# Rescheduling the first FFN's interleaved down-projection steps and adaLN gate columns over the Strassen unit loop

A Trainium2 kernel in Tile, reviewed for correctness before it was run.

## The reference

~~~python
import math
import jax
import jax.numpy as jnp
from jax import lax
import numpy as np
D_MODEL = 1024
BATCH = 1
SEQ = 512
DEPTH = 1
CTX_LEN = 256
GRID_W = 64
EPS = 1e-6
N_MOD = 9
D_FF = 2816
GLA_HEADS = 4
GLA_DK = D_MODEL // 8
GLA_DV = D_MODEL // 4
GLA_RANK = 16
GLA_TAU = 16.0
GLA_CHUNK = 64
DIFF_HEADS = 8
DIFF_DH = D_MODEL // 16
Q_BLOCK = 128
ROPE_BASE = 10000.0
GLA_QK = GLA_HEADS * GLA_DK
GLA_V = GLA_HEADS * GLA_DV
DIFF_QK = DIFF_HEADS * 2 * DIFF_DH
DIFF_V = DIFF_HEADS * 2 * DIFF_DH
IN_SPLITS = (GLA_QK, GLA_QK, GLA_V, GLA_V, 2 * GLA_RANK, DIFF_QK, DIFF_QK, DIFF_V, 2 * D_MODEL)
IN_COLS = 2 * GLA_QK + 2 * GLA_V + 2 * GLA_RANK + 2 * DIFF_QK + DIFF_V + 2 * D_MODEL
kernel_name = 'hybrid_gla_diffattn_macaron_dit'
def _rmsnorm(x, g):
    xf = x.astype(jnp.float32)
    y = xf * lax.rsqrt(jnp.mean(xf * xf, axis=-1, keepdims=True) + EPS)
    return (y * g.astype(jnp.float32)).astype(x.dtype)
def _modnorm(h, g, shift, scale):
    return _rmsnorm(h, g) * (1.0 + scale) + shift
def _swiglu(h, w1, w3, w2):
    return (jax.nn.silu(h @ w1) * (h @ w3)) @ w2
def _split_cols(p):
    idx = np.cumsum(IN_SPLITS)[:-1].tolist()
    return jnp.split(p, idx, axis=-1)
def _axial_rope(t, row, col):
    half = DIFF_DH // 2
    quarter = half // 2
    inv = ROPE_BASE ** (-np.arange(quarter, dtype=np.float32) / quarter)
    def rot(u, pos):
        ang = pos.astype(jnp.float32)[:, None] * inv[None, :]
        cos = jnp.cos(ang)[None, :, None, None, :].astype(u.dtype)
        sin = jnp.sin(ang)[None, :, None, None, :].astype(u.dtype)
        u1, u2 = u[..., :quarter], u[..., quarter:]
        return jnp.concatenate([u1 * cos - u2 * sin, u2 * cos + u1 * sin], axis=-1)
    return jnp.concatenate([rot(t[..., :half], row), rot(t[..., half:], col)], axis=-1)
def _gla_scan(q, k, v, logf, s0):
    b_, L, h, _ = q.shape
    dv = v.shape[-1]
    n = L // GLA_CHUNK
    def chunks(t):
        return t.astype(jnp.float32).reshape(b_, n, GLA_CHUNK, h, t.shape[-1]).transpose(1, 0, 3, 2, 4)
    tril = jnp.tril(jnp.ones((GLA_CHUNK, GLA_CHUNK), dtype=bool))[:, :, None]
    def step(state, inp):
        qc, kc, vc, gc = inp
        cum = jnp.cumsum(gc, axis=2)
        o_inter = jnp.einsum('bhtd,bhde->bhte', qc * jnp.exp(cum), state)
        rel = jnp.where(tril, cum[:, :, :, None, :] - cum[:, :, None, :, :], -jnp.inf)
        attn = jnp.einsum('bhtd,bhsd,bhtsd->bhts', qc, kc, jnp.exp(rel))
        o_intra = jnp.einsum('bhts,bhse->bhte', attn, vc)
        last = cum[:, :, -1:, :]
        new_state = (jnp.exp(last[:, :, 0, :])[..., None] * state
                     + jnp.einsum('bhsd,bhse->bhde', kc * jnp.exp(last - cum), vc))
        return new_state, o_inter + o_intra
    state, o = lax.scan(step, s0, (chunks(q), chunks(k), chunks(v), chunks(logf)))
    o = o.transpose(1, 0, 3, 2, 4).reshape(b_, L, h, dv)
    return o, state
def _gla_direction(q, k, v, lr, w2, bias, s0, reverse):
    logf = jax.nn.log_sigmoid((lr @ w2 + bias).astype(jnp.float32)) / GLA_TAU
    logf = logf.reshape(q.shape)
    if reverse:
        q, k, v, logf = jnp.flip(q, 1), jnp.flip(k, 1), jnp.flip(v, 1), jnp.flip(logf, 1)
    o, s = _gla_scan(q, k, v, logf, s0)
    if reverse:
        o = jnp.flip(o, 1)
    return o.astype(v.dtype), s
def _gla_heads(q, k, v, L):
    b_ = q.shape[0]
    return (q.reshape(b_, L, GLA_HEADS, GLA_DK) * (GLA_DK ** -0.5),
            k.reshape(b_, L, GLA_HEADS, GLA_DK),
            v.reshape(b_, L, GLA_HEADS, GLA_DV))
def _gla_head_out(o, gate, norm_g, w_branch):
    b_, L = o.shape[:2]
    y = _rmsnorm(o, norm_g.reshape(GLA_HEADS, GLA_DV)).reshape(b_, L, GLA_V)
    return (y * jax.nn.silu(gate)) @ w_branch
def _diff_block(q, k, v, lam):
    s = jnp.einsum('bqhcd,bkhcd->bhcqk', q, k).astype(jnp.float32) * (DIFF_DH ** -0.5)
    p = jax.nn.softmax(s, axis=-1)
    a = p[:, :, 0] - lam * p[:, :, 1]
    return jnp.einsum('bhqk,bkhe->bqhe', a.astype(v.dtype), v)
def _diff_latent(q, k, v, lam):
    b_, L = q.shape[:2]
    nb = L // Q_BLOCK
    qb = q.reshape((b_, nb, Q_BLOCK) + q.shape[2:]).swapaxes(0, 1)
    o = lax.map(lambda qq: _diff_block(qq, k, v, lam), qb)
    return o.swapaxes(0, 1).reshape((b_, L) + o.shape[3:])
def _diff_head_out(o, norm_g, lam_init, w_branch):
    b_, L = o.shape[:2]
    y = _rmsnorm(o, norm_g.reshape(DIFF_HEADS, 2 * DIFF_DH)).reshape(b_, L, DIFF_V)
    return (y * (1.0 - lam_init)) @ w_branch
def setup_inputs(seed: int = 0) -> dict:
    key = jax.random.key(seed)
    ks = jax.random.split(key, 30)
    f32 = jnp.float32
    def nrm(k, shape, scale):
        return jax.random.normal(k, shape, f32) * scale
    def gain(k, shape):
        return 1.0 + 0.02 * jax.random.normal(k, shape, f32)
    L = DEPTH
    return {
        'x': nrm(ks[0], (BATCH, SEQ, D_MODEL), 1.0),
        'c': nrm(ks[1], (BATCH, D_MODEL), 1.0),
        'ctx': nrm(ks[2], (BATCH, CTX_LEN, D_MODEL), 1.0),
        'c_ctx': nrm(ks[3], (D_MODEL,), 1.0),
        'w_ada': nrm(ks[4], (L, D_MODEL, N_MOD * D_MODEL), 0.5 * D_MODEL ** -0.5),
        'b_ada': nrm(ks[5], (L, N_MOD * D_MODEL), 0.02),
        'ffn1_norm': gain(ks[6], (L, D_MODEL)),
        'ffn1_w1': nrm(ks[7], (L, D_MODEL, D_FF), D_MODEL ** -0.5),
        'ffn1_w3': nrm(ks[8], (L, D_MODEL, D_FF), D_MODEL ** -0.5),
        'ffn1_w2': nrm(ks[9], (L, D_FF, D_MODEL), D_FF ** -0.5),
        'mix_norm': gain(ks[10], (L, D_MODEL)),
        'w_in': nrm(ks[11], (L, D_MODEL, IN_COLS), D_MODEL ** -0.5),
        'gla_gate_w2': nrm(ks[12], (L, 2, GLA_RANK, GLA_QK), GLA_RANK ** -0.5),
        'gla_gate_b': nrm(ks[13], (L, 2, GLA_QK), 0.1),
        'gla_out_norm': gain(ks[14], (L, GLA_V)),
        'diff_lambda': nrm(ks[15], (L, 4, DIFF_DH), 0.1),
        'diff_out_norm': gain(ks[16], (L, DIFF_V)),
        'w_branch_gla': nrm(ks[17], (L, GLA_V, D_MODEL), GLA_V ** -0.5),
        'w_branch_diff': nrm(ks[18], (L, DIFF_V, D_MODEL), DIFF_V ** -0.5),
        'w_out': nrm(ks[19], (L, D_MODEL, D_MODEL), D_MODEL ** -0.5),
        'ffn2_norm': gain(ks[20], (L, D_MODEL)),
        'ffn2_w1': nrm(ks[21], (L, D_MODEL, D_FF), D_MODEL ** -0.5),
        'ffn2_w3': nrm(ks[22], (L, D_MODEL, D_FF), D_MODEL ** -0.5),
        'ffn2_w2': nrm(ks[23], (L, D_FF, D_MODEL), D_FF ** -0.5),
        'final_norm': gain(ks[24], (D_MODEL,)),
    }
def reference(x, c, ctx, c_ctx, w_ada, b_ada, ffn1_norm, ffn1_w1, ffn1_w3, ffn1_w2, mix_norm, w_in,
              gla_gate_w2, gla_gate_b, gla_out_norm, diff_lambda, diff_out_norm, w_branch_gla,
              w_branch_diff, w_out, ffn2_norm, ffn2_w1, ffn2_w3, ffn2_w2, final_norm):
    b_, seq, _ = x.shape
    n_ctx = ctx.shape[1]
    rows = seq // GRID_W
    t = jnp.arange(rows * GRID_W, dtype=jnp.int32)
    t_row, t_col = t // GRID_W, t % GRID_W
    s0 = jnp.zeros((b_, GLA_HEADS, GLA_DK, GLA_DV), jnp.float32)
    xl, xc = x, ctx
    for i in range(DEPTH):
        last = i == DEPTH - 1
        lam_init = 0.8 - 0.6 * math.exp(-0.3 * i)
        ml = jnp.split((jax.nn.silu(c) @ w_ada[i] + b_ada[i])[:, None, :], N_MOD, axis=-1)
        mc = jnp.split((jax.nn.silu(c_ctx) @ w_ada[i] + b_ada[i])[None, None, :], N_MOD, axis=-1)
        xl = xl + 0.5 * ml[2] * _swiglu(_modnorm(xl, ffn1_norm[i], ml[0], ml[1]), ffn1_w1[i], ffn1_w3[i], ffn1_w2[i])
        xc = xc + 0.5 * mc[2] * _swiglu(_modnorm(xc, ffn1_norm[i], mc[0], mc[1]), ffn1_w1[i], ffn1_w3[i], ffn1_w2[i])
        gq_l, gk_l, gv_l, gg_l, lr_l, dq_l, dk_l, dv_l, mg_l = _split_cols(
            _modnorm(xl, mix_norm[i], ml[3], ml[4]) @ w_in[i])
        gq_c, gk_c, gv_c, gg_c, lr_c, dq_c, dk_c, dv_c, mg_c = _split_cols(
            _modnorm(xc, mix_norm[i], mc[3], mc[4]) @ w_in[i])
        gq_c, gk_c, gv_c = _gla_heads(gq_c, gk_c, gv_c, n_ctx)
        gq_l, gk_l, gv_l = _gla_heads(gq_l, gk_l, gv_l, seq)
        oc_f, sc_f = _gla_direction(gq_c, gk_c, gv_c, lr_c[..., :GLA_RANK], gla_gate_w2[i, 0], gla_gate_b[i, 0], s0, False)
        oc_b, sc_b = _gla_direction(gq_c, gk_c, gv_c, lr_c[..., GLA_RANK:], gla_gate_w2[i, 1], gla_gate_b[i, 1], s0, True)
        ol_f, _ = _gla_direction(gq_l, gk_l, gv_l, lr_l[..., :GLA_RANK], gla_gate_w2[i, 0], gla_gate_b[i, 0], sc_f, False)
        ol_b, _ = _gla_direction(gq_l, gk_l, gv_l, lr_l[..., GLA_RANK:], gla_gate_w2[i, 1], gla_gate_b[i, 1], sc_b, True)
        y_gla_l = _gla_head_out(ol_f + ol_b, gg_l, gla_out_norm[i], w_branch_gla[i])
        lam = (jnp.exp(jnp.sum(diff_lambda[i, 0] * diff_lambda[i, 1]))
               - jnp.exp(jnp.sum(diff_lambda[i, 2] * diff_lambda[i, 3])) + lam_init)
        dq_l = _axial_rope(dq_l.reshape(b_, seq, DIFF_HEADS, 2, DIFF_DH), t_row, t_col)
        dk_l = _axial_rope(dk_l.reshape(b_, seq, DIFF_HEADS, 2, DIFF_DH), t_row, t_col)
        dv_l = dv_l.reshape(b_, seq, DIFF_HEADS, 2 * DIFF_DH)
        dk_c = dk_c.reshape(b_, n_ctx, DIFF_HEADS, 2, DIFF_DH)
        dv_c = dv_c.reshape(b_, n_ctx, DIFF_HEADS, 2 * DIFF_DH)
        k_all = jnp.concatenate([dk_c, dk_l], axis=1)
        v_all = jnp.concatenate([dv_c, dv_l], axis=1)
        y_diff_l = _diff_head_out(_diff_latent(dq_l, k_all, v_all, lam), diff_out_norm[i], lam_init, w_branch_diff[i])
        ga_l, gb_l = jnp.split(jax.nn.sigmoid(mg_l), 2, axis=-1)
        xl = xl + ml[5] * ((ga_l * y_gla_l + gb_l * y_diff_l) @ w_out[i])
        if not last:
            y_gla_c = _gla_head_out(oc_f + oc_b, gg_c, gla_out_norm[i], w_branch_gla[i])
            od_c = _diff_block(dq_c.reshape(b_, n_ctx, DIFF_HEADS, 2, DIFF_DH), dk_c, dv_c, lam)
            y_diff_c = _diff_head_out(od_c, diff_out_norm[i], lam_init, w_branch_diff[i])
            ga_c, gb_c = jnp.split(jax.nn.sigmoid(mg_c), 2, axis=-1)
            xc = xc + mc[5] * ((ga_c * y_gla_c + gb_c * y_diff_c) @ w_out[i])
            xc = xc + 0.5 * mc[8] * _swiglu(_modnorm(xc, ffn2_norm[i], mc[6], mc[7]), ffn2_w1[i], ffn2_w3[i], ffn2_w2[i])
        xl = xl + 0.5 * ml[8] * _swiglu(_modnorm(xl, ffn2_norm[i], ml[6], ml[7]), ffn2_w1[i], ffn2_w3[i], ffn2_w2[i])
    return _rmsnorm(xl, final_norm)
_drawn_inputs = setup_inputs
def setup_inputs(seed=0):
    import zlib
    import numpy as np
    out = dict(_drawn_inputs(seed))
    spreads = {}
    factors = {'ffn1_norm': 8.0,
     'mix_norm': 8.0,
     'gla_gate_w2': 2.75,
     'gla_gate_b': 8.0,
     'gla_out_norm': 25.507,
     'diff_lambda': 4.778,
     'diff_out_norm': 64.0,
     'ffn2_norm': 33.562,
     'final_norm': 8.032}
    for name, (base, spread) in spreads.items():
        noise = np.random.default_rng([zlib.crc32(name.encode()), seed]).standard_normal(out[name].shape)
        drawn = base * np.exp(spread * noise) if base else spread * noise
        out[name] = jnp.asarray(drawn.astype(out[name].dtype))
    for name, factor in factors.items():
        out[name] = (out[name] * factor).astype(out[name].dtype)
    return out
~~~

## The kernel before

This version read memory that it had not written, or went out of bounds:

~~~text
RuntimeError: Attempt to read data for sbuf tensor gate_80 (id: 11) accessed memory that's uninitialized
~~~

Parts that the change does not touch are left out, as marked.

~~~python
import math
from contextlib import ExitStack
import numpy as np
import concourse.bass as bass
import concourse.tile as tile
from concourse import mybir
from concourse.masks import make_identity
F32 = mybir.dt.float32
F32R = mybir.dt.float32r
I32 = mybir.dt.int32
U8 = mybir.dt.uint8
AF = mybir.ActivationFunctionType
ALU = mybir.AluOpType
AX = mybir.AxisListType
PSUM = bass.MemoryType.PSUM
DRAM = bass.MemoryType.DRAM
P = 128
D = 1024
KT = D // P
TL = 512
TC = 256
T = TL + TC
FF = 2816
NF = FF // P
CHUNKS = [(0, 6), (6, 6), (12, 5), (17, 5)]
CHUNKS1 = [(f, 2) for f in range(0, 18, 2)] + [(18, 4)]
TH, LH, CH = T // 2, TL // 2, TC // 2
EPS = 1e-6
GH = 4
DH = 8
NL = 7
CK = 128
NCK = TL // CK
CW = CK + 1
PW = NCK * CW + TC + 1
C0 = NCK * CW
WPRI = 30
RB, WB = 2, 3
NH = 5
HN = TL // 2
HF = [(0, HN), (HN, HN)]
LAM_INIT = 0.8 - 0.6 * math.exp(-0.3 * 0)
V_BADA = 0
V_FFN1 = 72
V_MIX = 80
V_FFN2 = 88
V_FIN = 96
V_GLA = 104
V_DIFF = 112
V_GB = 120
VW = 128
def layer(tc, a, out, dump=None, stop=None):
    nc = tc.nc
    V, S, G, PE, SY = nc.vector, nc.scalar, nc.gpsimd, nc.tensor, nc.sync
    es = ExitStack()
    def pool(name, bufs=1, **kw):
        return es.enter_context(tc.tile_pool(name=name, bufs=bufs, **kw))
# ... lines 58 to 62 left out
    def big(nm):
        return ps.tile([P, 1024], F32, tag="big", name=nm, bufs=2)
    def sm(nm):
        return ps.tile([P, 512], F32, tag="sm", name=nm, bufs=2)
    def gm(nm):
        return ps.tile([P, 512], F32, tag="gm", name=nm, bufs=2)
# ... lines 69 to 72 left out
    def dbg(name, ap):
        if dump is not None and name in dump:
            SY.dma_start(dump[name], ap)
    ident = cst.tile([P, P], F32, name="ident")
    make_identity(nc, ident)
    ones = cst.tile([P, P], F32, name="ones")
    V.memset(ones, 1.0)
    vec = cst.tile([P, VW], F32, name="vec")
    SY.dma_start(vec, a["vecs"])
    mods = cst.tile([P, 72, 2], F32, name="mods")
    modA = cst.tile([P, 5, KT], F32, name="modA")
    loaded = [None]
    def wload(src, w=1024, eng=None, hold=None):
        pl, n, wt = (*hold, w) if hold else (wp, WB, 1024)
        raw = wp.tile([P, 1024], F32, tag="raw", name=u("raw"), bufs=RB)
        hi = pl.tile([P, wt], F32R, tag="whi", name=u("whi"), bufs=n)
        lo = pl.tile([P, wt], F32R, tag="wlo", name=u("wlo"), bufs=n)
# ... lines 90 to 99 left out
    def ada_dot(pool_, junk, sc, j, which):
        w = pool_.tile([P, D], F32, tag="adaw", name=u("adaw"), bufs=2)
# ... lines 102 to 115 left out
    def newton(pool_, y, v, shp, tag):
        t = pool_.tile(shp, F32, tag=tag + "t", name=u("nt"))
# ... lines 118 to 123 left out
    class Rms:
        def __init__(self, pool_, n):
            self.p, self.n, self.c = pool_, n, 0
            self.acc = pool_.tile([P, n], F32, tag="acc", name=u("acc"), bufs=2)
        def square(self):
# ... lines 129 to 131 left out
            self.sq = self.p.tile([P, self.n], F32, tag="sq", name=u("sq"), bufs=2)
# ... lines 133 to 146 left out
        def scale(self, start=None):
            nt = self.n // P
            pv = sm(u("pv"))
            with tc.issue_after(start) if start else ExitStack():
                for t in range(nt):
                    for i, q in enumerate((self.acc, self.sq)):
                        PE.matmul(pv[:, t:t + 1], q[:, t * P:(t + 1) * P], ones[:, 0:1], start=i == 0, stop=i == 1)
            v = self.p.tile([P, nt], F32, tag="rv", name=u("v"), bufs=2)
            y = self.p.tile([P, nt], F32, tag="ry", name=u("y"), bufs=2)
# ... lines 156 to 158 left out
        def finish(self, R, start=None, after=None):
            if not callable(R):
                R = lambda t, R=R: R[:, t * P:(t + 1) * P]
            nt = self.n // P
            y = self.scale(start)
            with tc.issue_after(after()) if after else ExitStack():
                for t in range(nt):
                    dg = self.p.tile([P, P], F32, tag="dg", name=u("dg"), bufs=3)
# ... lines 167 to 169 left out
    def mod_h(pool_, x_, R, k, m, i, ai, hh, hl):
        n = x_.shape[-1]
        h = pool_.tile([P, n], F32, tag="h", name=u("h"), bufs=2)
# ... lines 173 to 183 left out
    def lat_parts():
        return [hp.tile([P, KT, TL], F32R, tag=t, name=u(t)) for t in ("hH", "hL")]
    def new_h():
        return Parts(lat_parts(), hp.tile([P, 2, KT, TC], F32R, tag="hC", name=u("hC")))
# ... lines 188 to 197 left out
    class Ffn:
# ... lines 199 to 202 left out
        def psum(self):
            t = big(u("h13"))
            v = [t[:, :TL], t[:, TL:]]
            return v, [(lambda o0, n, q=q: q[:, o0:o0 + n]) for q in v]
        def up(self, f):
            pts, ds = self.psum()
# ... lines 209 to 213 left out
        def act(self, f, pts):
            fp, parts = self.fp, [(0, self.tot)] if f < NF - 1 else HF
            s, g = [fp.tile([P, self.tot], F32, tag=t, name=u(t), bufs=2) for t in ("s", "g")]
            gh, gl = [fp.tile([P, self.tot], F32R, tag=t, name=u(t), bufs=8) for t in ("gh", "gl")]
# ... lines 218 to 239 left out
        def run(self, first, parts, extra=None):
            prev = None
            for f0, nf in CHUNKS:
                for j in range(nf):
                    if f0 + j >= first:
                        self.up(f0 + j)
                    mark = self.mark
                    if j == 0 and prev is not None:
                        for m in range(KT):
                            mark = self.down(*prev, m, parts(m))
                    if extra is not None:
                        with tc.issue_after(mark):
                            extra(f0 + j)
                prev = (f0, nf)
    gate = cst.tile([P, 4, KT], F32, name="gate")
    xs1, th_es, xt_es = ExitStack(), ExitStack(), ExitStack()
    thp = th_es.enter_context(tc.tile_pool(name="thp", bufs=1, side="right"))
    xT = xt_es.enter_context(tc.tile_pool(name="xtp", bufs=1, side="right")).tile([P, KT, 2, TH], F32, name="xT")
    QN = 4 * TH
    homes = [hp.tile([P, KT * TL], F32R, tag=t, name=u(t)) for t in ("hH", "hL", "hC")]
    def quads(t):
        return [t[:, i * QN:(i + 1) * QN].rearrange("p (k n) -> p k n", k=4) for i in range(2)]
    B = {q: quads(t) for q, t in zip((0, 2, 3), homes)}
    B[1] = [thp.tile([P, 4, TH], F32R, tag="s", name=u("b1"), bufs=2) for _ in range(2)]
    spare = [t[:, 2 * QN:] for t in homes]
    xs = dr.tile([P, KT, 2, TH], F32, name="xs")
    w13 = a["f1w13"]
    HT = [(0, TH), (TH, TH)]
    h1 = Parts(B)
    h1.at = lambda i, k, o0, n: B[k // 4 * 2 + o0 // TH][i][:, k % 4, :]
    def psum2():
        t = [big(u("h13")) for _ in range(2)]
        return t, [(lambda o0, n, q=q: q[:, o0 // TH * 512:o0 // TH * 512 + TH]) for q in t]
    with tc.tile_pool(name="st", bufs=1) as sp_:
        scT = sp_.tile([P, KT, 32], F32, name="scT")
# ... lines 275 to 285 left out
        R = gm(u("R")), gm(u("R"))
        ars = {}
        def ada_sum(k):
            aw = sp_.tile([P, KT, 256], F32, tag="aw", name=u("aw"), bufs=5)
# ... lines 290 to 297 left out
            ars[k] = sp_.tile([P, 256], F32, tag="ar", name=u("ar"), bufs=3)
            S.activation(ars[k], pa[:, :256], AF.Copy)
            return mm.ins
        def ada_mods(k):
# ... lines 302 to 304 left out
            mt = sp_.tile([P, 2, 2], F32, tag="mt", name=u("mt"), bufs=3)
# ... lines 306 to 316 left out
        def tok(k):
            for i, (x_, R_) in enumerate(((xlat[:, k], R[0]), (xctx[:, k], R[1][:, :TC]))):
                V.scalar_tensor_tensor(x_, x_, modA[:, i, k:k + 1], halves(R_), op0=ALU.mult, op1=ALU.mult)
                S.activation(x_, x_, AF.Identity, bias=mods[:, k, i:i + 1])
            for t in range(2):
                hh, hl = (h1.at(i, k, t * TH, TH) for i in range(2))
                S.activation(hh, xT[:, k, t], AF.Copy)
                V.tensor_tensor(hl, xT[:, k, t], hh.bitcast(F32), op=ALU.subtract)
        with tc.issue_after(r1.finish(lambda t: R[t // 4][:, (t % 4) * P:(t % 4 + 1) * P], after=ahead)):
            ada_mods(1)
            mark = ada_sum(2)
# ... lines 328 to 338 left out
    rg = ffn_es.enter_context(tc.tile_pool(name="ring", bufs=1))
    sf = sf_es.enter_context(tc.tile_pool(name="sf", bufs=1))
# ... lines 341 to 347 left out
    def sums():
        return sf.tile([P, D], F32, tag="Y", name=u("Y"), bufs=1)
    ring = {}
    def new_g(f):
        ring[f] = tuple(rg.tile([P, 2, TH], F32R, tag=t, name=u(t), bufs=4) for t in ("gh", "gl"))
# ... lines 353 to 358 left out
    Tq = [[pl.tile([P, 4, TH], F32R, tag=f"T{q}", name=u("T")) for pl in (thp, sf)] for q in range(4)]
# ... lines 360 to 376 left out
    adp = ada_es.enter_context(tc.tile_pool(name="adp", bufs=1, side="right"))
    sr = ada_es.enter_context(tc.tile_pool(name="sr", bufs=1, side="right"))
    sc = adp.tile([P, 2, D], F32, name="sc")
# ... lines 380 to 382 left out
    pairs, ones_ = list(range(16, 40)), list(range(40, 72))
    def more_ada():
        if pairs:
            for j in pairs[:2]:
                ada_dot(adp, sums, sc, j, (0, 1))
                if j < 24:
                    G.tensor_scalar(mods[:, j, :], mods[:, j, :], vec[:, V_BADA + j:V_BADA + j + 1], None,
                                    op0=ALU.add)
                    G.tensor_scalar(gate[:, 0:2, j - 16], mods[:, j, :], 0.5, None, op0=ALU.mult)
            del pairs[:2]
        else:
            for j in ones_[:4]:
                ada_dot(adp, sums, sc, j, (0,))
            del ones_[:4]
    def split_w(raw, hi, lo):
        S.activation(hi, raw, AF.Copy)
        V.tensor_tensor(lo, raw, hi.bitcast(F32), op=ALU.subtract)
        return hi, lo
    def ring_w(raw):
        return split_w(raw, *(wp.tile([P, 1024], F32R, tag=t, name=u(t), bufs=WB) for t in ("whi", "wlo")))
    def prep(p, i):
        X = wp.tile([P, 1024], F32, tag="raw", name=u("raw"), bufs=RB)
        L = sf.tile([P, 1024], F32, tag="L", name=u("L"), bufs=1)
        A = sf.tile([P, 512], F32, tag="A", name=u("A"), bufs=1)
        Y = sums()
# ... lines 408 to 423 left out
            ks = slice(c0 + k * P, c0 + (k + 1) * P)
            hi, lo = w[0][:, ks], w[1][:, ks]
            bh, bl = op[0][:, k, :], op[1][:, k, :]
            PE.matmul(dst, lo, bh, start=first and k == 0, stop=False, skip_group_check=True)
            PE.matmul(dst, hi, bl, start=False, stop=False, skip_group_check=True)
            mm = PE.matmul(dst, hi, bh, start=False, stop=k == 3, skip_group_check=True)
        return mm.ins
    ss = {}
    def small(tag):
        return sr.tile([P, TH], F32, tag=tag, name=u(tag), bufs=1)
    def unit(p, i, w, fills, nxt):
        t = big(u("st"))
        pa, pf, pe = t[:, :TH], t[:, 512:512 + TH], sm(u("pe"))[:, :TH]
        X, Y = w[0], w[1]
        def out(q, c, neg, add=None, psum=None):
            f, h = 2 * p + q // 2, q % 2
            sq = s[:, q, :]
            if i == 0:
                if psum is None:
                    V.tensor_tensor(sq, c, add, op=ALU.add)
                return S.activation(sq, sq if psum is None else psum, AF.Silu, scale=-1.0 if neg else 1.0)
            if psum is None:
                V.tensor_tensor(c, c, add, op=ALU.add)
            src = c if psum is None else psum
            if neg:
                V.scalar_tensor_tensor(sq, src, -1.0, sq, op0=ALU.mult, op1=ALU.mult)
            else:
                V.tensor_tensor(sq, sq, src, op=ALU.mult)
            gh, gl = (g[:, h, :] for g in ring[f])
            S.activation(gh, sq, AF.Copy)
            V.tensor_tensor(gl, sq, gh.bitcast(F32), op=ALU.subtract)
        if i == 0:
            s = ss[p] = thp.tile([P, 4, TH], F32, tag="s", name=u("s"), bufs=2)
            new_g(2 * p)
            new_g(2 * p + 1)
        s = ss[p]
        L, S4 = late(w)
        prod(pa, X, 0, B[0], True)
        c1 = small("c1")
        S.activation(c1, pa, AF.Copy)
        prod(pf, X, 512, Tq[0], True)
        prod(pa, Y, 0, Tq[3], False)
        c2 = small("c2")
        S.activation(c2, pa, AF.Copy)
        for f in fills[:2]:
            f()
        if not fills:
            prod(pe, L, 0, B[2], True)
            out(0, c1, False, pe)
        prod(pa, Y, 512, Tq[1], False)
        c3 = small("c3")
        S.activation(c3, pa, AF.Copy)
        for f in fills[2:]:
            f()
        nw = prep(*nxt) if nxt else None
        out(3, c3, True, pf)
        more_ada()
        prod(pa, L, 512, Tq[2], False)
        out(2, None, True, psum=pa)
        if fills:
            prod(pe, L, 0, B[2], True)
            out(0, c1, False, pe)
        prod(pf, S4, 0, B[3], True)
        out(1, c2, False, pf)
        return nw
    w2d = a["f1w2"]
    def down_w(f0, nf, m, eng=None, hold=None):
        off = f0 * D + m * nf * P
        return wload(w2d[:, off:off + nf * P], nf * P, eng, hold)
    LAT, CTX = (slice(0, LH), TL), (slice(LH, TH), TC)
    def down(f0, nf, w, c0, seg):
        (sl, n), (wh, wl) = seg, w
        pt = gm(u("dn"))
        o_ = halves(pt[:, :n])
        for j in range(nf):
            ks = slice(c0 + j * P, c0 + (j + 1) * P)
            gh, gl = (g[:, :, sl] for g in ring[f0 + j])
            mm3(o_, wh[:, ks], wl[:, ks], gh, gl, j == 0, j == nf - 1)
        return o_
    def down_add(p, m, wd):
        if m % 4 == 0:
            wd[0] = wload(w2d[:, 2 * p * D + m * 256:2 * p * D + (m + 4) * 256])
        y = sr.tile([P, 2, TH], F32, tag="yd", name=u("yd"), bufs=2)
        for i, seg in enumerate((LAT, CTX)):
            S.activation(y[:, :, seg[0]], down(2 * p, 2, wd[0], m % 4 * 256, seg), AF.Copy, scale=gate[:, i, m:m + 1])
        G.dma_start(xs[:, m], y, accum_op=ALU.add)
    units = [(p, i) for p in range(1, NF // 2) for i in range(2)]
    w = prep(*units[0])
    SY.dma_start(xs, a["x"])
    wd = [None]
    for n, (p, i) in enumerate(units):
        fills = [lambda m=4 * i + j: down_add(p - 1, m, wd) for j in range(4)] if p < NF // 2 - 1 else []
        w = unit(p, i, w, fills, units[n + 1] if n + 1 < len(units) else None)
    assert not pairs and not ones_
    ada_bias(3, 5, (0, 1))
    ada_bias(5, 9, (0,))
    ada_es.close()
    sf_es.close()
    th_es.close()
    V.tensor_scalar(gate[:, 2, :], mods[:, 40:48, 0], 0.5, None, op0=ALU.mult)
    V.tensor_scalar(gate[:, 3, :], mods[:, 64:72, 0], 0.5, None, op0=ALU.mult)
    mod_scale(2, V_MIX, 4, 0)
    mod_scale(3, V_MIX, 4, 1)
    mod_scale(4, V_FFN2, 7, 0)
    if dump is not None and "mods" in dump:
        V.memset(mods[:, 40:, 1], 0.0)
    dbg("mods", mods)
    xp = xs1.enter_context(tc.tile_pool(name="xp", bufs=1, side="right"))
    xl = xp.tile([P, KT, TL], F32, name="xl")
    xc = xp.tile([P, KT, TC], F32, name="xc")
    n2_es = ExitStack()
    n2 = n2_es.enter_context(tc.tile_pool(name="n2", bufs=1, side="right"))
    rl, rc = Rms(n2, TL), Rms(n2, TC)
    dnw, held = ffn_es.enter_context(tc.tile_pool(name="dnw", bufs=1)), []
    with tc.high_priority(offset=WPRI):
        for m in range(KT):
            SY.dma_start(halves(xl[:, m, :]), xs[:, m, :, :LH])
        for m in range(KT):
            SY.dma_start(halves(xc[:, m, :]), xs[:, m, :, LH:])
    def down_last(w, seg, x_, gt):
        o_ = down(*CHUNKS1[-1], w, 0, seg)
        V.scalar_tensor_tensor(halves(x_), o_, gt, halves(x_), op0=ALU.mult, op1=ALU.add)
    for m in range(KT):
        w = down_w(*CHUNKS1[-1], m, hold=(dnw, NH) if m < NH else None)
        down_last(w, LAT, xl[:, m, :], gate[:, 0, m:m + 1])
        held += [w] * (m < NH)
        rl.add(xl[:, m, :])
    R2 = big(u("R"))
    rl.finish(R2)
    hx = new_h()
    for m in range(KT):
        w = held[m] if m < NH else down_w(*CHUNKS1[-1], m, G)
        down_last(w, CTX, xc[:, m, :], gate[:, 1, m:m + 1])
        rc.add(xc[:, m, :], G)
        mod_h(n2, xl[:, m, :], R2[:, :TL], m, 3, 0, 2, *[hx.at(q, m, 0, TL) for q in range(2)])
    dbg("x1", xl)
    dbg("c1", xc)
# ... lines 561 to 566 left out
    xsp = dr.tile([P, KT, TL], F32, name="xsp")
    SY.dma_start(xsp, xl)
    mgd = dr.tile([16, P, TL], F32, name="mgd")
    def gemm_lat(blks, eng=None):
        ws = [wload(a["win"][b], eng=eng) for b in blks]
        pts = [gm(u("pl")) for _ in blks]
        for k in range(KT):
            for w, pt in zip(ws, pts):
                mm_k(lambda o0, n: pt[:, o0:o0 + n], w, hx, k, [(0, TL)])
        return pts
    def mgate(pool_, tag, j, eng=None):
        pt, = gemm_lat([49 + j], eng)
        t = pool_.tile([P, TL], F32, tag=tag, name=u("mg"), bufs=2)
# ... lines 580 to 582 left out
    ydp = yp_es.enter_context(tc.tile_pool(name="ydp", bufs=1))
    yD = ydp.tile([P, DH, TL], F32, tag="y0", name="yD")
    def gemm_fm(blk):
# ... lines 586 to 588 left out
        for k in range(KT):
            mm_k(lambda o0, n: pl if o0 == 0 else pc[:, :n], w, hx, k, [(0, TL), (TL, TC)])
        return pl, pc
    def tm_items(blk, nt, consume):
        w = []
        def item(t2):
            if not w:
                w.extend(wload(a["win"][blk + i]) for i in range(2))
            pt = gm(u("ptm"))
# ... lines 598 to 607 left out
            consume(t2, pt)
        return [lambda t2=t2: item(t2) for t2 in range(0, nt, 2)]
    def weave(gen, items):
        items = list(items)
# ... lines 612 to 616 left out
    nlam = cst.tile([P, 1], F32, name="nlam")
    with tc.tile_pool(name="lmp", bufs=1) as lp:
        dl = lp.tile([P, 4, 64], F32, name="dl")
        SY.dma_start(dl, a["dlam"].to_broadcast([P, 256]).rearrange("p (a b) -> p a b", a=4))
        lj = lp.tile([P, 2, 64], F32, name="lj")
        lam2 = lp.tile([P, 2], F32, name="lam2")
# ... lines 623 to 627 left out
    with tc.tile_pool(name="dqp", bufs=1) as dq:
        cs_t = dq.tile([P, 2, TL], F32, name="cs_t")
        SY.dma_start(cs_t, a["rope"])
        swap = list(range(16, 32)) + list(range(16))
        def rope(src, dst, scale):
            sw = dq.tile([P, TL], F32, tag="sw", name=u("sw"), bufs=1)
            t1 = dq.tile([P, TL], F32, tag="t1", name=u("t1"), bufs=2)
            V.stream_shuffle(sw, src, swap)
            V.scalar_tensor_tensor(t1, src, scale, cs_t[:, 0, :], op0=ALU.mult, op1=ALU.mult)
            V.scalar_tensor_tensor(sw, sw, scale, cs_t[:, 1, :], op0=ALU.mult, op1=ALU.mult)
            dst = t1 if dst is None else dst
            V.tensor_tensor(dst, t1, sw, op=ALU.add)
            return dst
        def diff_q(pl):
            qh = dq.tile([P, TL], F32R, tag="qh", name=u("qh"), bufs=1)
            QQ = dq.tile([P, 2, 2, TL], F32R, tag="QQ", name=u("QQ"), bufs=3)
            qr = rope(pl, None, 0.125)
            S.activation(qh, qr, AF.Copy)
            V.tensor_tensor(qr, qr, qh.bitcast(F32), op=ALU.subtract)
            for i, src in enumerate((qh.bitcast(F32), qr)):
                for c in range(2):
                    for d in range(2):
# ... lines 650 to 652 left out
        def diff_k(blk):
            pl, pc = gemm_fm(blk)
            kr = dp.tile([P, T], F32, tag="kr", name=u("kr"), bufs=1)
            kh = dp.tile([P, T], F32R, tag="kh", name=u("kh"), bufs=1)
            KK = dp.tile([P, 2, T], F32R, tag="KK", name=u("KK"), bufs=3)
# ... lines 658 to 666 left out
        def diff_items(un, st):
            b0 = un * 6
            def fq(hh):
                st[f"q{hh}"] = diff_q(gemm_lat([b0 + hh])[0])
            def fk(hh):
                st[f"k{hh}"] = diff_k(b0 + 2 + hh)
            def fv0():
                st["v"] = tuple(dp.tile([P, 6, 256], F32R, tag=t, name=u(t), bufs=2) for t in ("vh", "vl"))
            def ev(t2, pt):
# ... lines 676 to 678 left out
                V.tensor_tensor(vl[:, t2:t2 + 2, :], p2, vh[:, t2:t2 + 2, :].bitcast(F32), op=ALU.subtract)
            r = [lambda: fq(0), lambda: fk(0)]
            tm = tm_items(b0 + 4, 6, ev)
            r += [lambda: (fv0(), tm[0]())] + tm[1:]
            return r + [lambda: fq(1), lambda: fk(1)]
        def attend(un, st):
            vh, vl = st["v"]
            def score(i):
                QQ = st[f"q{i // 4}"]
                KK = st[f"k{i // 4}"]
                qs = slice((i % 4) * P, (i % 4 + 1) * P)
                e = dp.tile([P, 2, T], F32, tag="e", name=u("e"), bufs=2)
                st4 = dp.tile([P, 6], F32, tag="st4", name=u("st4"), bufs=4)
# ... lines 692 to 706 left out
            def flip(i, e):
                if i % 2 == 0:
                    aT[i // 2] = tuple(dp.tile([P, 6, 256], F32R, tag=t, name=u(t), bufs=1) for t in ("ah", "al"))
# ... lines 710 to 717 left out
            def value(i2):
# ... lines 719 to 722 left out
                for j in range(6):
                    mm3(op[:, :256], vh[:, j, es_], vl[:, j, es_], ah[:, j, :], al[:, j, :], j == 0, j == 5)
                S.activation(yD[:, un * 2 + hh, half * 256:(half + 1) * 256], op[:, :256], AF.Copy)
            prev = None
            for i in range(8):
                e = score(i)
                yield
                if i >= 3 and i % 2 == 1:
                    value((i - 3) // 2)
                if prev is not None:
                    flip(i - 1, prev)
                prev = e
# ... lines 735 to 739 left out
        st = {}
        for hh, pl in enumerate(gemm_lat([0, 1], G)):
            st[f"q{hh}"] = diff_q(pl)
        mgate(dq, "t1", 0, G)
# ... lines 744 to 750 left out
        dp = df_es.enter_context(tc.tile_pool(name="dfp", bufs=1))
        its = diff_items(0, st)
        for it in its[1:5] + its[6:]:
            it()
        for un in range(1, 4):
            nst = {}
            weave(attend(un - 1, st), diff_items(un, nst))
            st = nst
        vD = cst.tile([P, DH, 4], F32, name="vD")
        def head_sums(un):
            pv = sm(u("pvd"))
            for hd in (2 * un, 2 * un + 1):
                sq = dq.tile([P, TL], F32, tag="t1", name=u("sqd"), bufs=2)
                S.activation(sq, yD[:, hd, :], AF.Square)
                for t in range(4):
                    c = hd % 2 * 4 + t
                    PE.matmul(pv[:, c:c + 1], sq[:, t * P:(t + 1) * P], ones[:, 0:1], start=True, stop=True)
            V.tensor_scalar(vD[:, 2 * un:2 * un + 2, :], pv[:, :8].rearrange("p (h t) -> p h t", h=2), 1.0 / 128, EPS,
                            op0=ALU.mult, op1=ALU.add)
        its = [lambda j=j: mgate(dq, "t1", j) for j in range(2, 10)]
        for un in range(3):
            its.insert(2 + 2 * un, lambda un=un: (its_mg.pop(0)(), head_sums(un)))
        its_mg = [its.pop(k) for k in (7, 5, 3)]
        weave(attend(3, st), its)
# ... lines 775 to 777 left out
    ygp = yp_es.enter_context(tc.tile_pool(name="ygp", bufs=1))
    yG = ygp.tile([P, KT, TL], F32, tag="y1", name="yG")
    gc_es = ExitStack()
    gcp = gc_es.enter_context(tc.tile_pool(name="gcp", bufs=1))
    msk = gcp.tile([P, NL, P], U8, name="msk")
    gG = gcp.tile([P, KT], F32, name="gG")
    V.tensor_scalar(gG, vec[:, V_GLA:V_GLA + KT], 0.5, None, op0=ALU.mult)
    pres = gcp.tile([P, GH, 2, PW], F32, name="pres")
    def lat(ap):
        return ap[:, :C0].rearrange("p (c t) -> p c t", t=CW)
    gi = gc_es.enter_context(tc.tile_pool(name="gip", bufs=1))
# ... lines 789 to 793 left out
    def branch(br, j, th, yhl):
# ... lines 795 to 798 left out
        for k in range(KT):
            mm_k(lambda o0, n: pt[:, o0:o0 + n], w, yhl, k, [(0, TL)])
        if br == 1:
            V.scalar_tensor_tensor(z, th, 1.0, pt, op0=ALU.add, op1=ALU.mult)
        else:
            V.scalar_tensor_tensor(th, th, 1.0, pt, op0=ALU.add, op1=ALU.mult)
            V.tensor_tensor(z, z, th, op=ALU.add)
# ... lines 806 to 808 left out
    lp = lr_es.enter_context(tc.tile_pool(name="lrp", bufs=1, side="right"))
    selb_ = gi.tile([P, 8, P], F32, tag="sg", name="selb_", bufs=2)[0:8]
    SY.dma_start(selb_, a["selb"])
    selb = gi.tile([P, 12, P], F32R, tag="v", name="selb", bufs=2)[0:8]
# ... lines 813 to 818 left out
    yr = lp.tile([P, DH, 4], F32, name="yr")
# ... lines 820 to 823 left out
    rh = gi.tile([P, TL], F32R, tag="y", name="ryh", bufs=1)[0:8, :]
    rl_ = gi.tile([P, T], F32R, tag="k", name="ryl", bufs=2)[0:8, :TL]
    S.activation(rh, ry[0:8, :], AF.Copy)
    V.tensor_tensor(rl_, ry[0:8, :], rh.bitcast(F32), op=ALU.subtract)
    gD = lp.tile([P, DH], F32, name="gD")
    V.tensor_scalar(gD, vec[:, V_DIFF:V_DIFF + DH], 1.0 - LAM_INIT, None, op0=ALU.mult)
    def head_norm(hd):
        R = sm(u("Rd"))
# ... lines 832 to 834 left out
    w2h = lp.tile([P, 1024], F32R, name="w2h")
    S.activation(w2h, w2f, AF.Copy)
    V.tensor_tensor(w2h[64:128, :], w2f[64:128, :], w2h[64:128, :].bitcast(F32), op=ALU.subtract)
    lrs = lp.tile([P, T], F32R, name="lrs")
# ... lines 839 to 846 left out
    def gate_exp(hd):
        for d in range(2):
# ... lines 849 to 853 left out
            ab = abs_[hd, d] = lp.tile([P, T], F32, tag="ab", name=u("ab"), bufs=8)
            pd = pres[:, hd, d, :]
            S.activation(ab, z[:, :T], AF.Abs, bias=gb)
            V.tensor_scalar(lat(pd)[:, :, 1:], z[:, :TL].rearrange("p (c t) -> p c t", t=CK), gb, 0.0,
                            op0=ALU.add, op1=ALU.min)
            V.tensor_scalar(pd[:, C0 + 1:], z[:, TL:T], gb, 0.0, op0=ALU.add, op1=ALU.min)
            ge = S.activation(ab, ab, AF.Exp, scale=-1.0).ins
            G.memset(lat(pd)[:, :, 0:1], 0.0)
# ... lines 862 to 869 left out
    def gla_items(hd):
        b0 = 24 + hd * 6
        st = {}
        def fq():
            st["q"] = gi.tile([P, TL], F32, tag="q", name=u("q"), bufs=2)
            S.activation(st["q"], gemm_lat([b0])[0], AF.Copy, scale=float(128 ** -0.5))
        def fk():
            k = st["k"] = gi.tile([P, T], F32, tag="k", name=u("k"), bufs=2)
# ... lines 878 to 880 left out
        def alloc():
            st["v"] = gi.tile([P, 6, 256], F32, tag="v", name=u("v"), bufs=2)
        def alloc2():
            st["sg"] = gi.tile([P, 4, 256], F32, tag="sg", name=u("sg"), bufs=2)
        def ev(t2, pt):
            S.activation(st["v"][:, t2:t2 + 2, :], pt.rearrange("p (a b) -> p a b", a=2), AF.Copy)
        def eg(t2, pt):
            p2 = pt.rearrange("p (a b) -> p a b", a=2)
            th = gi.tile([P, 2, 256], F32, tag="y", name=u("th"), bufs=1)
            S.activation(th, p2, AF.Tanh, scale=0.5)
            V.scalar_tensor_tensor(st["sg"][:, t2:t2 + 2, :], th, 1.0, p2, op0=ALU.add, op1=ALU.mult)
        tv, tg = tm_items(b0 + 2, 6, ev), tm_items(b0 + 4, 4, eg)
        return st, [fq, fk, lambda: (alloc(), tv[0]()), *tv[1:], lambda: (alloc2(), tg[0]()), *tg[1:]]
    st, its = gla_items(0)
    for hd in range(GH):
# ... lines 896 to 913 left out
    with tc.tile_pool(name="glp", bufs=1) as gp:
        IT = 1.0 / 16.0
        def gla_core(hd, st, tail):
            q, k, v, sg = (st[n] for n in ('q', 'k', 'v', 'sg'))
            pf, pb = pres[:, hd, 0, :], pres[:, hd, 1, :]
            lf, lb = lat(pf), lat(pb)
            c4 = lambda ap: ap.rearrange("p (c t) -> p c t", t=CK)
            qi = gp.tile([P, 2, TL], F32, tag="qi", name=u("qi"), bufs=1)
            ki = gp.tile([P, 2, T], F32, tag="ki", name=u("ki"), bufs=1)
            dec = gp.tile([P, 2, NCK], F32, tag="dec", name=u("dec"), bufs=2)
            bc = lambda ap: ap.to_broadcast([P, NCK, CK])
            V.tensor_tensor(c4(ki[:, 0, :TL]), bc(lf[:, :, CK:CW]), lf[:, :, 1:], op=ALU.subtract)
            V.tensor_tensor(ki[:, 0, TL:], pf[:, PW - 1:PW].to_broadcast([P, TC]), pf[:, C0 + 1:], op=ALU.subtract)
# ... lines 927 to 936 left out
            stt = gp.tile([P, 2, NCK, 256], F32, tag="stt", name=u("stt"), bufs=1)
            kts = {}
            def keys(d):
                order = list(range(NCK)) if d == 0 else list(range(NCK - 1, -1, -1))
                kt = kts[d] = gp.tile([P, 5, P], F32, tag="kt", name=u("kt"), bufs=1)
                tp = big(u("kt"))
                for i, c0 in enumerate([TL, TL + P] + [ch * P for ch in order[:-1]]):
                    PE.transpose(tp[:, i * P:(i + 1) * P], ki[:, d, c0:c0 + P], ident)
                S.activation(kt, tp[:, :640].rearrange("p (a b) -> p a b", a=5), AF.Copy)
            def states(d):
                order = list(range(NCK)) if d == 0 else list(range(NCK - 1, -1, -1))
                kt = kts[d]
                sps = [sm(u("sp")) for _ in range(2)]
                sp = [t[:, h * 256:(h + 1) * 256] for t in sps for h in range(2)]
                for i in range(2):
                    PE.matmul(sp[0], kt[:, i, :], v[:, 4 + i, :], start=i == 0, stop=i == 1)
                for i, ch in enumerate(order[:-1]):
                    PE.matmul(sp[i + 1], kt[:, 2 + i, :], v[:, ch, :], start=True, stop=True)
                S.activation(stt[:, d, order[0], :], sp[0], AF.Copy)
                for i, ch in enumerate(order[:-1]):
                    V.scalar_tensor_tensor(stt[:, d, order[i + 1], :], stt[:, d, ch, :], dec[:, d, ch:ch + 1],
                                           sp[i + 1], op0=ALU.mult, op1=ALU.add)
            ee, ams, ys = {}, {}, {}
            def factors(hf):
                hs = slice(hf * 256, hf * 256 + 256)
                eq = gp.tile([P, NL, 256], F32, tag="eq", name=u("eq"), bufs=1)
                ek = gp.tile([P, NL, 256], F32, tag="ek", name=u("ek"), bufs=1)
# ... lines 964 to 982 left out
            def scores(hf):
                eq, ek = ee[hf]
                am = ams[hf] = gp.tile([P, 2, P], F32, tag="am", name=u("am"), bufs=1)
                for l0 in (-1, 3):
                    pt = big(u("pa")).rearrange("p (l c t) -> p l c t", l=4, c=2)
                    for l in range(l0, l0 + 4):
                        for c in range(2):
                            ch = slice(c * P, (c + 1) * P)
                            cg = slice((2 * hf + c) * P, (2 * hf + c + 1) * P)
                            if l < 0:
                                PE.matmul(pt[:, l - l0, c, :], k[:, cg], q[:, cg], start=True, stop=True)
                            else:
                                PE.matmul(pt[:, l - l0, c, :], ek[:, l, ch], eq[:, l, ch], start=True, stop=True)
                    for l in range(l0, l0 + 4):
                        if l < 0:
                            V.scalar_tensor_tensor(am, pt[:, 0], 2.0, ident[:, None, :].to_broadcast([P, 2, P]),
                                                   op0=ALU.mult, op1=ALU.mult)
                        else:
                            V.copy_predicated(am, msk[:, l:l + 1, :].to_broadcast([P, 2, P]), pt[:, l - l0])
            def outs(hf):
                am = ams[hf]
                op = sm(u("go")).rearrange("p (c t) -> p c t", c=2)
                y = ys[hf] = gi.tile([P, 2, 256], F32, tag="y", name=u("y"), bufs=1)
                ss = gp.tile([P, 2], F32, tag="ss", name=u("ss"), bufs=2)
                vv = gp.tile([P, 2], F32, tag="vv", name=u("vv"), bufs=2)
                rr = gp.tile([P, 2], F32, tag="rr", name=u("rr"), bufs=2)
# ... lines 1009 to 1052 left out
            yield
            tail[:] = [lambda: flips(1)]
        tail = []
        for hd in range(GH):
            if hd < GH - 1:
                nst, its = gla_items(hd + 1)
            else:
                its = [lambda j=j: mgate(gi, "q", j) for j in range(10, 16)]
                its.insert(3, lambda: None)
                th3 = pres.rearrange("p h d t -> p (h d t)")[:, :3 * TL].rearrange("p (a t) -> p a t", a=3)
                def start():
                    bs["y"] = Parts(lat_parts())
                    bs["z"] = hp.tile([P, KT, TL], F32, tag="hC", name="z")
                    split(bs["y"].lat, yD)
                its += [start, *[lambda j=j: branch(1, j, th3[:, j % 3, :], bs["y"]) for j in range(KT)]]
            core = gla_core(hd, st, tail)
            if hd == 0:
# ... lines 1070 to 1081 left out
    xp = xs2.enter_context(tc.tile_pool(name="xp2", bufs=1, side="right"))
    xl = xp.tile([P, KT, TL], F32, name="xl2")
    SY.dma_start(xl, xsp)
    n3 = xs2.enter_context(tc.tile_pool(name="n3", bufs=1, side="right"))
    wop = yp_es.enter_context(tc.tile_pool(name="wop", bufs=1))
    with tc.tile_pool(name="brp", bufs=1, side="right") as bp:
        yhl = [bp.tile([P, KT, TL], F32R, name=n) for n in ("yh", "yl")]
        split(yhl, yG)
        zh = ydp.tile([P, KT, TL], F32R, tag="y0", name="zh")
        zl = ygp.tile([P, KT, TL], F32R, tag="y1", name="zl")
        wo = []
        for j in range(KT):
            if j % 2 == 0:
                wo.append(wload(a["wout"][j // 2], hold=(wop, KT // 2)))
            branch(0, j, bp.tile([P, TL], F32, tag="mg", name=u("mgl"), bufs=2), Parts(yhl))
    hx = Parts(lat_parts())
    w0 = hp.tile([P, 2, 2, D], F32R, tag="hC", name="w0")
# ... lines 1099 to 1101 left out
    def w_out(h, m):
        o0, n = HF[h]
        sl = slice(o0, o0 + n)
        w = wo[m] if m < len(wo) else wload(a["wout"][m], eng=G if h and m % 2 else None)
        pt = gm(u("po"))
        for k in range(KT):
            mm = mm_k(lambda o_, n_: pt[:, :n_], w, Parts((zh, zl)), k, [(o0, n)])
        V.scalar_tensor_tensor(xl[:, m, sl], pt[:, :n], gate[:, 2, m:m + 1], xl[:, m, sl],
                               op0=ALU.mult, op1=ALU.add)
        r3[h].add(xl[:, m, sl])
        return mm
    def norm3(h, start, after):
        o0, n = HF[h]
        R = sm(u("R3"))
# ... lines 1116 to 1125 left out
    for m in range(KT):
        w_out(0, m)
        if m in (4, 6):
            i = m // 2 - 2
            raw = wp.tile([P, 1024], F32, tag="raw", name=u("raw"), bufs=RB)
            SY.dma_start(raw, a["f2w13"][0, i])
            S.activation(w0[i][0], raw, AF.Copy)
            G.tensor_tensor(w0[i][1], raw, w0[i][0].bitcast(F32), op=ALU.subtract)
    norm3(0, w_out(1, 0), lambda: w_out(1, 1))
    for m in range(2, KT):
        w_out(1, m)
    up2.append(([wload(f2.w13[1, i], eng=G) for i in range(2)], *f2.psum()))
    norm3(1, up_half(0, 0), lambda: up_half(1, 0))
    yp_es.close()
    dbg("x2", xl)
# ... lines 1141 to 1144 left out
    with tc.tile_pool(name="ffn2", bufs=1) as fp:
        f2.fp = fp
        for f in range(2):
            up_half(f, 1)
            f2.act(f, up2[f][1])
        f2.run(2, lambda m: [(xl[:, m, :], 0, TL, gate[:, 3, m:m + 1])])
        out_f = out[0].rearrange("(p k t) -> p k t", p=P, k=KT)
        out_t = out[1].rearrange("(t p d) -> t p d", p=P, d=D)
        held = []
        xg = hp.tile([P, KT, TL], F32, tag="hH", name="xg")
        for o0, n in HF:
# ... lines 1156 to 1163 left out
            if o0:
                tok = [big(u("tok")) for _ in range(n // P)]
                def flip(ks):
                    for k in ks:
                        for t, pt in enumerate(tok):
                            mm = PE.transpose(pt[:, k * P:(k + 1) * P], xg[:, k, o0 + t * P:o0 + (t + 1) * P], ident)
                    return mm.ins
                y = rf.scale(flip(range(4)))
                flip(range(4, KT))
                for t, pt in enumerate(tok):
                    for hs in (slice(0, D // 2), slice(D // 2, D)):
                        o = fp.tile([P, D // 2], F32, tag="ft", name=u("ft"), bufs=4)
                        if t % 2 == 0:
                            V.tensor_scalar(o, pt[:, hs], y[:, t:t + 1], None, op0=ALU.mult)
                        else:
                            S.activation(o, pt[:, hs], AF.Copy, scale=y[:, t:t + 1])
                        SY.dma_start(out_t[t][:, hs], o)
                break
            R = sm(u("Rf"))
            rf.finish(R)
            for k in range(0, KT, 2):
                o = fp.tile([P, 2, n], F32, tag="fo", name=u("fo"), bufs=4)
# ... lines 1186 to 1191 left out
def _w2(w, chunks):
    b = w.reshape(NF, P, KT, P)
    return np.concatenate([b[f0:f0 + nf].transpose(1, 2, 0, 3).reshape(P, -1) for f0, nf in chunks], axis=1)
def _cols(v):
    return v.reshape(-1, P).T
def arrange(inp):
# ... lines 1198 to 1210 left out
    for n in "12":
        r[f"f{n}w13"] = np.stack([_fm(g[f"ffn{n}_w1"][0], NF), _fm(g[f"ffn{n}_w3"][0], NF)], axis=1)
        r[f"f{n}w2"] = _w2(g[f"ffn{n}_w2"][0], CHUNKS1 if n == "1" else CHUNKS)
    w = g["w_in"][0]
    gq, gk, gv, gg, lr, dq, dk, dv, mg = np.split(
# ... lines 1216 to 1242 left out
    r["rope"] = np.stack([np.tile(cos, (2, 1)), np.tile(sin, (2, 1))], axis=1)
# ... lines 1244 to 1251 left out
def kernel(**inputs):
# ... lines 1253 to 1256 left out
    aps = {k: nc.dram_tensor(k, v.shape, mybir.dt.from_np(v.dtype), kind="ExternalInput").ap()
           for k, v in arrays.items()}
    out = nc.dram_tensor("out", (2, HN * D), F32, kind="ExternalOutput").ap()
# ... lines 1260 to 1265 left out
~~~

## The change

The first FFN overlaps its up-projection units with down-projection steps that scale by `gate` and accumulate into `xs`. The gate columns come from `more_ada`, two columns per call, so the change starts the down steps one unit later and adds two `more_ada` calls, before units 1 and 2. Unit 2 takes eight down steps to catch up, and from unit 3 on the schedule is the same as before. The fills are now split in half around the `Y` product, and an assertion checks that every down step is consumed.

~~~diff
--- before.py
+++ after.py
@@ -464,17 +464,17 @@
         prod(pf, X, 512, Tq[0], True)
         prod(pa, Y, 0, Tq[3], False)
         c2 = small("c2")
         S.activation(c2, pa, AF.Copy)
-        for f in fills[:2]:
+        for f in fills[:len(fills) // 2]:
             f()
         if not fills:
             prod(pe, L, 0, B[2], True)
             out(0, c1, False, pe)
         prod(pa, Y, 512, Tq[1], False)
         c3 = small("c3")
         S.activation(c3, pa, AF.Copy)
-        for f in fills[2:]:
+        for f in fills[len(fills) // 2:]:
             f()
         nw = prep(*nxt) if nxt else None
         out(3, c3, True, pf)
         more_ada()
@@ -510,11 +510,16 @@
     units = [(p, i) for p in range(1, NF // 2) for i in range(2)]
     w = prep(*units[0])
     SY.dma_start(xs, a["x"])
     wd = [None]
-    for n, (p, i) in enumerate(units):
-        fills = [lambda m=4 * i + j: down_add(p - 1, m, wd) for j in range(4)] if p < NF // 2 - 1 else []
-        w = unit(p, i, w, fills, units[n + 1] if n + 1 < len(units) else None)
+    downs = [(p, m) for p in range(NF // 2 - 2) for m in range(KT)]
+    for n, un in enumerate(units):
+        if n in (1, 2):
+            more_ada()
+        fills = [lambda d=d: down_add(*d, wd) for d in downs[:(0, 4, 8)[min(n, 2)] if n < 3 else 4]]
+        del downs[:len(fills)]
+        w = unit(*un, w, fills, units[n + 1] if n + 1 < len(units) else None)
+    assert not downs
     assert not pairs and not ones_
     ada_bias(3, 5, (0, 1))
     ada_bias(5, 9, (0,))
     ada_es.close()
~~~

## The check

The check is the build for the chip, then a run in the instruction-level simulator with its race detector on. The run must end, and the outputs must be finite and agree with the reference within bounds. The ways it can end:

A. it passes
B. a data race: two accesses to the same memory (SBUF, PSUM or DRAM) that nothing orders, a PSUM bank conflict among them
C. a semaphore race: a wait that different increments can meet, or an increment or clear that is not ordered with a wait and can change what the wait sees
D. deadlock or hang: instructions wait on each other for ever, whether the build finds the cycle, the simulator stops, or the run times out
E. NaN or inf turns up in an output or on the way
F. wrong values: finite, but they differ from the reference by more than the check allows
G. a read of memory that was never written or still holds another tile's data, or an access out of bounds
H. the build refuses the kernel: no space, an operand or instruction that the hardware rules do not allow, or a check of the builder such as low-precision accumulation
I. the chip stops the program with an error

## The review, before the run

**Gate columns (the earlier failure).** `more_ada` writes `gate[:, 0:2, j - 16]` for two values of j per call. `down_add` reads `gate[:, i, m:m + 1]`.
- Unit 0 has no fills; its own call writes columns 0 and 1.
- Before unit 1 the extra call writes columns 2 and 3. Unit 1 reads columns 0–3, all written. Its own call then writes 4 and 5.
- Before unit 2 the extra call writes 6 and 7. Unit 2 reads 4–7 for pair 0, then 0–3 for pair 1.

Every read now follows its write in program order, so Tile orders the G write before the S read. Both halves of `gate[:, 0:2]` come from `ada_dot(..., (0, 1))`. The bias for j = 16..23 is added once, since `ada_bias` starts at chunk 3.

**Counts.** There are 20 units. `downs` has 9 × 8 = 72 entries. The slice takes 0, 4, 8, then 4 for n = 3..17, which is 12 + 60 = 72. Units 18 and 19 get empty fills, as before, and `assert not downs` holds. `pairs` needs 12 calls and `ones_` needs 8. There are 22 calls, and the last two loop over empty lists. Both assertions hold.

**The g ring, `bufs=4`.** Pair 1 is written in unit 1 and first read by a down step in unit 2. At unit 2, `new_g(4)` and `new_g(5)` are called before pair 0 has finished being read, so six tiles are named. A slot is taken only at the first write, which is in unit 3 (`i == 1`). Pair 0's last reader is step (0, 7) in unit 2. Pair 1's last reader is (1, 7) in unit 3, ahead of pair 3's writes in unit 5. The ring suffices.

**Weight slots (`whi`/`wlo`, three each).** This place deserves the least trust, because unit 2 now makes two `wload` calls and the body of `late` is not shown. Assume L is the one late tile that takes a ring slot.
- The first w2 tile can take X's slot, since both X products precede the fills.
- `prod(pa, Y, 512, ...)` precedes the second half of the fills, so the second w2 tile can take Y's slot or the first w2 tile's slot.
- L holds one slot to the end of the unit, and `prep` finds the other two free.

Each wait is for earlier work. If S4 also takes a ring slot, the waits fall on Y, L and S4 products that do not depend on the new tiles, so ready work can still proceed. `wd[0]` is replaced only when `m % 4 == 0`, and each half of unit 2 starts at such an m.

**The `Y` tile, `bufs=1`.** It is shared by `prep` and by the scratch output of `ada_dot`. `more_ada` already ran between `prep` and the next unit's `late`, so the extra calls add no new kind of ordering.

**Empty-fills path at unit 0.** It runs `prod(pe, L, 0, B[2], True)` and `out(0, ...)` early. Unit 18 already took this path with i = 0. The operands exist: `late` runs first, and B and Tq are built before the loop. PSUM tiles keep their tags and counts.

**`xs` accumulation.** The Trainium skill's DMA page says an accumulating DMA reads its destination and writes it later, so overlapping ones must be ordered by completion. `xs` is a Tile DRAM tile, and the `SY.dma_start(xs, a["x"])` load precedes every accumulate. Step (1, m) follows (0, m) on the same `xs[:, m]`, so Tile sees the conflict. Inside unit 2 the eight steps touch eight different m. `yd` with two buffers is released by DMA completion.

**Python and shapes.** `lambda d=d` binds early. `down_add(*d, wd)` passes p directly where the old code passed p − 1, and `downs` starts at p = 0. The offset `2 * p * D + m * 256` matches the two-tile chunks. The conditional inside the slice parses as intended.

**Numerics.** Each m still accumulates over p in the same order, and no operand changes.

The remaining risk is mostly code that the earlier failure kept from running, and the hidden `prep` and `late` bodies.

A 82%, B 3%, C 1%, D 5%, E 1%, F 4%, G 3%, H 1%, I 0%

Forecast: A

## The result

The version gave wrong values.

~~~text
output 0 (1, 512, 1024): relative error 1.037e+00 (under 2e-2 is asked for); farthest at (0, 508, 810): 53.37583541870117 for -44.820350646972656
~~~

## The repair

A later version passed the same check. Against the failing version:

~~~diff
--- before.py
+++ after.py
@@ -477,19 +477,19 @@
             f()
         nw = prep(*nxt) if nxt else None
         out(3, c3, True, pf)
         more_ada()
         prod(pa, L, 512, Tq[2], False)
         out(2, None, True, psum=pa)
         if fills:
             prod(pe, L, 0, B[2], True)
             out(0, c1, False, pe)
-        prod(pf, S4, 0, B[3], True)
+        prod(pf, S4, 0, B[3], False)
         out(1, c2, False, pf)
         return nw
     w2d = a["f1w2"]
     def down_w(f0, nf, m, eng=None, hold=None):
         off = f0 * D + m * nf * P
         return wload(w2d[:, off:off + nf * P], nf * P, eng, hold)
     LAT, CTX = (slice(0, LH), TL), (slice(LH, TH), TC)
     def down(f0, nf, w, c0, seg):
         (sl, n), (wh, wl) = seg, w
~~~

## Why

The fault is one flag in `unit`, in lines that the change did not touch. `pf` is one PSUM region, `t[:, 512:512 + TH]`, used in this order:

- `prod(pf, X, 512, Tq[0], True)` starts it with a first product.
- `out(3, c3, True, pf)` adds that product to `c3`.
- `prod(pf, S4, 0, B[3], True)` issues its first matmul with `start=first and k == 0`, so it overwrites the first product.
- `out(1, c2, False, pf)` adds `pf` to `c2`.

The seven products have the shape of the Winograd form of Strassen's scheme. Call the first product P5 and the last P3. `c2` is P1 + P6, taken from `pa` after `X`·`B[0]` and `Y`·`Tq[3]`. `c3` adds P7.

In that scheme one output is P1 + P6 + P7 + P5, which `out(3)` forms and then negates. Another is P1 + P6 + P5 + P3, which must be `out(1)`. With P3 = (A12 − S2)·B22, P6 = S2·(B22 − T1), P5 = S1·T1, S1 − S2 = A11 and T1 = B12 − B11, the second sum is A11·B12 + A12·B22, the wanted block. The failing version left S1·T1 out of it.

`out(1)` has q = 1, so `f, h = 2 * p + q // 2, q % 2` gives tile f = 2p, token half 1. The error therefore entered all 20 units: p = 1 to 10, in both the `Silu` factor (i = 0) and the multiplied factor (i = 1). It went through the down-projection, into `xs` for p up to 8 and through `down_last` into `xl` and `xc` for p = 9 and 10, then through attention and the rest. The values were finite but far off: "relative error 1.037e+00".

No checker objects to it. Every byte read had been written, Tile ordered the accesses, and the matmuls carry `skip_group_check=True`.

The line was already in the kernel before. That version stopped on the `gate_80` read, so its output was never compared. The reschedule removed that stop and let the older fault show.

The repair's one changed line passes `False`, so P3 accumulates onto P5. `pa` is handled in the same way: it is copied out, then extended with `False`. This is a cure, not a silenced check. It is the only line in the repair and the later version passed, so the new fill schedule, the extra `more_ada` calls and the split fills are not at fault.

The bodies of `prep` and `late` are left out, so the roles of `X`, `Y`, `L`, `S4` and `Tq` are read from the products and the names. How much each affected tile contributed to the 1.037 is not settled.

## On a chip

It would do the same harm on a chip. The Trainium skill's PSUM page says a matmul with `first_mm` clears the written bits of its bank and quadrants and overwrites its output, and that a mistake with the flags of groups sharing a bank and quadrant shows up as wrong results, not as an error. No chip run is shown.

## The review in hindsight

The review closed numerics with "Each m still accumulates over p in the same order, and no operand changes." That compares the version with its predecessor. It assumed the predecessor's arithmetic was right, although the predecessor had stopped on an uninitialised read and never had its output compared. The review even wrote "The remaining risk is mostly code that the earlier failure kept from running", but did not then trace that code's arithmetic. It gave F 4%.

The evidence was on the page. `prod(pf, X, 512, Tq[0], True)` and `prod(pf, S4, 0, B[3], True)` both start the same region. Under "Empty-fills path" and "PSUM tiles keep their tags and counts" the review looked at existence and slots, never at the start flags.

Listing what each `out` receives would have shown it. There are seven products, and P5 reached only `out(3)`. In the Winograd form it must also enter `out(1)`, and expanding that sum leaves S1·T1 unaccounted for. The sibling region `pa` passes `False` on every product after its first.

The closures of the gate columns, fill counts and rings agree with the passing repair, which left those lines alone.

## What to carry to other kernels

When the version before stopped early with an error, nothing has compared its outputs, so an unchanged line deserves the same tracing as a changed one. For each PSUM region that receives several products, list every start flag and every read, and write out the sum that each read should see. A second start on a partial sum that is still needed drops it without an error from the chip. In a fast matrix-multiply scheme, expand each output symbolically and check that every product reaches each output it belongs to.
